# A change to a kernel

A Trainium2 kernel in Tile. Each change is traced through the code before it is run; then its result is given, and at the end why.

## The inputs

From the reference program:

~~~python
D_MODEL = 1024
BATCH = 1
SEQ = 1024
DEPTH = 1
DEC_BATCH = 8
DEC_SEQ = 1
PAST_LEN = 8192
PAGE_SIZE = 128
D_LRU = D_MODEL // 2
D_S5 = D_MODEL - D_LRU
D_MIX = D_LRU + D_S5
LRU_HEADS = 8
LRU_HEAD_DIM = D_LRU // LRU_HEADS
CONV_W = 4
LRU_C = 8.0
S5_GROUP = 16
S5_GROUPS = D_S5 // S5_GROUP
S5_STATE = 64
D_FF = int(math.ceil(8 * D_MODEL / 3 / 256)) * 256
EPS = 1e-6
DT_MIN = 1e-3
DT_MAX = 1e-1
kernel_name = 'hymba_rglru_s5_adaln_decode_step'
F32 = jnp.float32
_first_inputs = setup_inputs
_narrow_inputs = setup_inputs
~~~

The reference program's inputs, by name, type and shape:

~~~text
x_prompt: float32 [1, 1024, 1024]
x_sample: float32 [8, 1, 1024]
state_conv: float32 [1, 8, 3, 512]
state_lru: float32 [1, 8, 512]
state_s5_re: float32 [1, 8, 32, 64]
state_s5_im: float32 [1, 8, 32, 64]
c_prompt: float32 [1, 1024]
c_sample: float32 [8, 1024]
ada_w: float32 [1, 1024, 6144]
ada_b: float32 [1, 6144]
norm1_g: float32 [1, 1024]
w_in: float32 [1, 1024, 1536]
conv_w: float32 [1, 4, 512]
conv_b: float32 [1, 512]
lru_wa: float32 [1, 8, 64, 64]
lru_ba: float32 [1, 512]
lru_wx: float32 [1, 8, 64, 64]
lru_bx: float32 [1, 512]
lru_lambda: float32 [1, 512]
s5_lambda_re: float32 [1, 32, 64]
s5_lambda_im: float32 [1, 32, 64]
s5_log_dt: float32 [1, 32]
s5_b_re: float32 [1, 32, 64, 16]
s5_b_im: float32 [1, 32, 64, 16]
s5_c_re: float32 [1, 32, 16, 64]
s5_c_im: float32 [1, 32, 16, 64]
s5_d: float32 [1, 512]
s5_w_glu: float32 [1, 512, 1024]
g_lru_out: float32 [1, 512]
g_s5_out: float32 [1, 512]
w_out: float32 [1, 1024, 1024]
norm2_g: float32 [1, 1024]
ffn_w_gate: float32 [1, 1024, 2816]
ffn_w_up: float32 [1, 1024, 2816]
ffn_w_down: float32 [1, 2816, 1024]
final_norm_g: float32 [1024]
~~~

## The kernel

This version passes the check below. Parts that the changes do not touch are left out, as marked.

~~~python
import math
from contextlib import ExitStack
import concourse.bass as bass
import concourse.tile as tile
from concourse import mybir
from concourse.masks import make_identity
from concourse._compat import with_exitstack
F32 = mybir.dt.float32
F32R = mybir.dt.float32r
I32 = mybir.dt.int32
AF = mybir.ActivationFunctionType
ALU = mybir.AluOpType
PSUM = bass.MemoryType.PSUM
DRAM = bass.MemoryType.DRAM
P = 128
T = 1024
NS = 8
TT = T + NS
NC = 3
CW = TT // NC
D = 1024
DK = D // P
FF = 2816
NFF = FF // P
GROUPS = (6, 6, 6, 4)
EPS = 1e-6
MAGIC = 1.5 * 2.0 ** 23
LOG2E = 1.4426950408889634
LN2_HI = 0.693145751953125
LN2_LO = 1.42860677e-06
PI2_A = 6.28125
PI2_B = 1.9350051879882812e-03
PI2_C = 3.0198649e-07
PI_SAFE = 3.1415925
PACK = [
    ("ada_b", 48), ("n1", 8), ("n2", 8), ("nf", 8), ("cw", 16), ("cb", 4), ("ba", 4), ("bx", 4),
    ("lam", 4), ("gl", 4), ("gs", 4), ("lr", 16), ("li", 16), ("ldt", 16), ("dk", 8),
    ("cst", 96), ("l0", 32), ("h0r", 128), ("h0i", 128),
]
PACK_AT, _o = {}, 0
for _n, _w in PACK:
    PACK_AT[_n] = (_o, _w)
    _o += _w
PACK_W = _o
@with_exitstack
def body(ctx, tc, a, o, dbg=None):
    nc = tc.nc
# ... lines 48 to 54 stand in the diff
    dr = ctx.enter_context(tc.tile_pool(name="dr", bufs=1, space=DRAM))
    def tt(out, x, y, op, e=None):
        (e or V).tensor_tensor(out=out, in0=x, in1=y, op=op)
    def mul(out, x, y, e=None):
        tt(out, x, y, ALU.mult, e)
    def add(out, x, y, e=None):
        tt(out, x, y, ALU.add, e)
    def sub(out, x, y, e=None):
        tt(out, x, y, ALU.subtract, e)
    def ts(out, x, s1, op0, s2=None, op1=None, e=None):
        if op1 is None:
            (e or V).tensor_scalar(out=out, in0=x, scalar1=s1, scalar2=None, op0=op0)
        else:
            (e or V).tensor_scalar(out=out, in0=x, scalar1=s1, scalar2=s2, op0=op0, op1=op1)
    def stt(out, x, s, op0, y, op1):
        V.scalar_tensor_tensor(out=out, in0=x, scalar=s, in1=y, op0=op0, op1=op1)
    def f(name, w=TT, dt=F32):
        return fp.tile([P, w], dt, tag="F", name=name)
    hpool = []
    def chunk(name, w=CW):
        return hpool[0].tile([P, w], F32, tag="C", bufs=6, name=name)
    def small(name, pt=None):
        psm_t = (pt or psm).tile([P, 512], F32, tag="sm", name=name)
        return psm_t
    def split(hi, lo, src):
        S.activation(hi, src, AF.Copy)
        tt(lo, src, hi.bitcast(F32), ALU.subtract)
    pk = cp.tile([P, PACK_W], F32, name="pk")
    nc.sync.dma_start(out=pk, in_=a["pack"])
    def par(name):
        s, w = PACK_AT[name]
        return pk[:, s:s + w]
    ct = cp.tile([P, DK, 9], F32, name="ct")
    nc.sync.dma_start(out=ct, in_=a["ct"])
    xs = []
    for d in range(DK):
# ... lines 91 to 93 left out
    def load_w(src, name, n=1024, pool=None, tags=("wh", "wl")):
        wf = wp.tile([P, n], F32, tag="wf", bufs=3, name=f"wf_{name}")
        nc.sync.dma_start(out=wf, in_=src)
        q = pool or wp
        wh = q.tile([P, n], F32R, tag=tags[0], name=f"wh_{name}")
        wl = q.tile([P, n], F32R, tag=tags[1], name=f"wl_{name}")
        split(wh, wl, wf)
        return wh, wl
    ident = cp.tile([P, P], F32, name="ident")
# ... lines 103 to 109 left out
    sel = cp.tile([P, 16], F32, name="sel")
# ... lines 111 to 116 left out
    def mm3(ps, w, x, first, last):
        (wh, wl), (xh, xl) = w, x
        PE.matmul(ps, lhsT=wh, rhs=xh, start=first, stop=False)
        PE.matmul(ps, lhsT=wh, rhs=xl, start=False, stop=False)
        PE.matmul(ps, lhsT=wl, rhs=xh, start=False, stop=last)
    def cols(pair, c):
        return tuple(t[:, c * CW:(c + 1) * CW] for t in pair)
    def wcols(pair, k):
        return tuple(t[:, k * P:(k + 1) * P] for t in pair)
    def acc_bank(name):
        t = pm.tile([P, 512], F32, tag="mm", name=name)
        return t[:, 0:CW]
    def rstd(ss, n, name, dst, w=CW):
# ... lines 130 to 137 left out
        for c in range(0, k, 3):
            m = min(3, k - c)
            dg = (chunk if hpool else f)(f"dg_{name}{c}", 3 * P).rearrange("p (a b) -> p a b", a=3)[:, 0:m]
            tt(dg, ident.unsqueeze(1).to_broadcast([P, m, P]), r[:, c:c + m].unsqueeze(2).to_broadcast([P, m, P]), ALU.mult)
            e = min(w, (c + m) * P) - c * P
            pb = small(f"pb_{name}{c}")
            for i in range(m):
                o_ = i * P
                l = min(P, e - o_)
                PE.matmul(pb[:, o_:o_ + l], lhsT=ones, rhs=dg[:, i, P - l:], start=True, stop=True)
            S.activation(dst[:, c * P:c * P + e], pb[:, 0:e], AF.Copy)
    mod = cp.tile([P, 6, DK, 9], F32, name="mod")
    adab = par("ada_b").rearrange("p (a d) -> p a d", a=6)
    def ada_slice(pieces, part, d0, name, stage=None):
        pa = pad.tile([P, 512], F32, tag="pa", name=f"pa_{name}")
        for pc in range(2):
            if stage is None:
                wf = ad.tile([P, 4, 256], F32, tag="ad", name=f"ad_{name}_{pc}")
            else:
                wf = stage(f"ad_{name}_{pc}", 1024).rearrange("p (a b) -> p a b", a=4)
            nc.sync.dma_start(out=wf, in_=pieces[:, 4 * pc:4 * pc + 4])
            for st in range(4):
                PE.matmul(pa[32 * st:32 * st + 32, 0:256], lhsT=sct[:, 4 * pc + st], rhs=wf[:, st],
                          start=pc == 0, stop=pc == 1, tile_position=(0, 32 * st))
        sb = ad.tile([P, 256], F32, tag="adas", name=f"adas_{name}")
        S.activation(sb, pa[:, 0:256], AF.Copy)
        pt = small(f"pmod_{name}")
        for i in range(2):
            PE.matmul(pt[:, i * 16:i * 16 + 9], lhsT=sb[:, i * P:(i + 1) * P], rhs=sel[:, 0:9], start=True, stop=True)
        if part == 0:
            dst, b = mod[:, 0:2, d0], adab[:, 0:2, d0]
        else:
            dst, b = mod[:, part, d0:d0 + 2], adab[:, part, d0:d0 + 2]
        tt(dst, pt[:, 0:32].rearrange("p (a b) -> p a b", a=2)[:, :, 0:9], b.unsqueeze(2).to_broadcast([P, 2, 9]), ALU.add)
    rest = [(p, d) for p in (2, 4, 3, 5) for d in range(0, DK, 2)]
    def ada_rest(n):
        for _ in range(min(n, len(rest))):
            p, d = rest.pop(0)
# ... lines 176 to 369 stand in the diff
        if d == 0:
            S.activation(ss, xs[d], AF.Square)
        else:
            q = f(f"sq1_{d}")
            last_sq = S.activation(q, xs[d], AF.Square)
# ... lines 375 to 384 stand in the diff
        ts(n, n, MAGIC, ALU.subtract)
        stt(r, n, -LN2_HI, ALU.mult, x, ALU.add)
        stt(r, n, -LN2_LO, ALU.mult, r, ALU.add)
        ts(q, r, 1.0 / 5040, ALU.mult)
        for k in (720, 120, 24, 6, 2, 1):
            stt(q, q, 1.0 / k, ALU.add, r, ALU.mult)
        ts(n, n, -126.0, ALU.max, 127.0, ALU.min)
        e = tmp(w, I32)
        ts(e, n, 127.0, ALU.add, 2.0 ** 23, ALU.mult)
        stt(out, q, 1.0, ALU.add, e.bitcast(F32), ALU.mult)
    def cmul(or_, oi, ar, ai, br, bi, w, e=None):
        t1, t2, t3, t4 = tmp(w), tmp(w), tmp(w), tmp(w)
        shp = list(ar.shape)
        v = [t[:, :].rearrange("p (a b) -> p a b", b=shp[2]) if len(shp) == 3 else t for t in (t1, t2, t3, t4)]
        mul(v[0], ar, br, e)
        mul(v[1], ai, bi, e)
        mul(v[2], ar, bi, e)
        mul(v[3], ai, br, e)
        sub(or_, v[0], v[1], e)
        add(oi, v[2], v[3], e)
    lr, li = par("lr"), par("li")
    dt_ = cp.tile([P, 16], F32, name="dt_")
    acc_exp(dt_, par("ldt"), 16)
    x1 = tmp(16)
    mul(x1, lr, dt_)
    mag = cp.tile([P, 16], F32, name="mag")
    acc_exp(mag, x1, 16)
    th = tmp(16)
    mul(th, li, dt_)
    nn, rr, ra = tmp(16), tmp(16), tmp(16)
    ts(nn, th, 1.0 / (2 * math.pi), ALU.mult, MAGIC, ALU.add)
    ts(nn, nn, MAGIC, ALU.subtract)
    stt(rr, nn, -PI2_A, ALU.mult, th, ALU.add)
    stt(rr, nn, -PI2_B, ALU.mult, rr, ALU.add)
    stt(rr, nn, -PI2_C, ALU.mult, rr, ALU.add)
    ts(rr, rr, PI_SAFE, ALU.min, -PI_SAFE, ALU.max)
    stt(ra, rr, -1.0, ALU.mult, rr, ALU.max)
# ... lines 422 to 425 left out
    def unit(c_, s_):
        n1, n2 = tmp(16), tmp(16)
# ... lines 428 to 434 left out
    apw = cp.tile([P, 2, 16, 9], F32, name="apw")
    apr = cp.tile([P, 2, 16, 8], F32, name="apr")
# ... lines 437 to 439 left out
    mul(apw[:, 1, :, 1], cs[:, 1], mag)
    for m in (1, 2, 4):
        bc = [apw[:, ri, :, m:m + 1].to_broadcast([P, 16, m]) for ri in (0, 1)]
        cmul(apw[:, 0, :, m + 1:2 * m + 1], apw[:, 1, :, m + 1:2 * m + 1],
             apw[:, 0, :, 1:m + 1], apw[:, 1, :, 1:m + 1], bc[0], bc[1], 16 * m)
    for j in range(8):
        G.tensor_copy(apr[:, :, :, j], apw[:, :, :, 7 - j])
    den, q1, q2, nr = tmp(16), tmp(16), tmp(16), tmp(16)
# ... lines 448 to 450 left out
    V.reciprocal(den, den)
    abr, abi = apw[:, 0, :, 1], apw[:, 1, :, 1]
    ts(nr, abr, 1.0, ALU.subtract)
    fr, fi = cp.tile([P, 16], F32, name="fr"), cp.tile([P, 16], F32, name="fi")
    mul(q1, nr, lr)
    mul(q2, abi, li)
    add(fr, q1, q2)
    mul(fr, fr, den)
    mul(q1, abi, lr)
    mul(q2, nr, li)
    sub(fi, q1, q2)
    mul(fi, fi, den)
    mag8 = cp.tile([P, 16], F32, name="mag8")
    mul(mag8, mag, mag)
    mul(mag8, mag8, mag8)
    mul(mag8, mag8, mag8)
    e2 = cp.tile([P, 2, 16, 7], F32, name="e2")
    prev = (cs[:, 0], cs[:, 1])
    for k in range(10):
        if k < 2:
            nx = cp.tile([P, 2, 16], F32, name=f"rot{k}")
            cur = (nx[:, 0], nx[:, 1])
        elif k < 9:
            cur = (e2[:, 0, :, k - 2], e2[:, 1, :, k - 2])
        else:
            break
# ... lines 477 to 517 stand in the diff
    acc_exp(z, l1, 4)
    ts(l2, z, 2.0, ALU.add)
    V.reciprocal(l2, l2)
    mul(z, z, l2)
    mul(s2, z, z)
    ts(q, s2, 1.0 / 19, ALU.mult)
    for k in (17, 15, 13, 11, 9, 7, 5, 3):
        stt(q, q, 1.0 / k, ALU.add, s2, ALU.mult)
    stt(q, q, 1.0, ALU.add, z, ALU.mult)
    ts(l1, lam, 0.0, ALU.min, 8.0, ALU.mult)
    cl = cp.tile([P, 4], F32, name="cl")
# ... lines 529 to 534 stand in the diff
        w = load_w(a["w_in"][4 + m], f"in{4 + m}")
        lx = f(f"lx{m}")
        for c in range(NC):
            b = project(w, hn, DK, c, f"lx{m}")
            S.activation(lx[:, c * CW:(c + 1) * CW], b, AF.Copy)
        cw = [par("cw")[:, 4 * k + m:4 * k + m + 1] for k in range(4)]
        t = f(f"xc{m}")
        ts(t, lx, cw[3], ALU.mult, par("cb")[:, m:m + 1], ALU.add)
        for k in range(3):
            stt(t[:, 3 - k:T], lx[:, 0:T - 3 + k], cw[k], ALU.mult, t[:, 3 - k:T], ALU.add)
            stt(t[:, T:TT], cst[:, m, k], cw[k], ALU.mult, t[:, T:TT], ALU.add)
        xc.append(t)
        G.tensor_copy(ol[:, m, 0:3], lx[:, T - 3:T])
        G.tensor_copy(ol[:, m, 12:28], cst[:, m, 1:3].rearrange("p k b -> p (k b)"))
        G.tensor_copy(ol[:, m, 28:36], lx[:, T:TT])
        ada_rest(2)
    gt = []
    for m in range(4):
        w = load_w(a["w_in"][8 + m], f"in{8 + m}")
        t = f(f"gt{m}")
        for c in range(NC):
            b = project(w, hn, DK, c, f"gt{m}")
            S.activation(t[:, c * CW:(c + 1) * CW], b, AF.Gelu_apprx_tanh)
        gt.append(t)
        ada_rest(1)
    g2n = cp.tile([P, DK, 9], F32, name="g2n")
    for d in range(DK):
        ts(g2n[:, d], mod[:, 4, d], 1.0, ALU.add, par("n2")[:, d:d + 1], ALU.mult)
    hr = par("h0r").rearrange("p (q b) -> p q b", q=16)
    hi = par("h0i").rearrange("p (q b) -> p q b", q=16)
    ar = apw[:, 0, :, 1:2].to_broadcast([P, 16, 8])
    ai = apw[:, 1, :, 1:2].to_broadcast([P, 16, 8])
    w = [sp.tile([P, 4, 144], F32, tag="t4", bufs=4, name=f"sst{i}").rearrange("p a b -> p (a b)")[:, 0:128].rearrange("p (q b) -> p q b", q=16) for i in range(4)]
    mul(w[0], ar, hr, G)
    mul(w[1], ai, hi, G)
    mul(w[2], ar, hi, G)
    mul(w[3], ai, hr, G)
    sub(w[0], w[0], w[1], G)
    add(w[2], w[2], w[3], G)
    add(fin[:, 0, :, 1:9], w[0], vs[:, 0], G)
    add(fin[:, 1, :, 1:9], w[2], vs[:, 1], G)
    nc.sync.dma_start(out=o["o_s5"], in_=fin)
    s5ctx.close()
    hp = ctx.enter_context(tc.tile_pool(name="hp", bufs=14))
    hpool.append(hp)
    def h_(name, w=TT, dt=F32):
        return hp.tile([P, w], dt, tag="H", name=name)
    wf = wp.tile([P, 2, 4, P], F32, tag="wf", bufs=3, name="wabf")
    G.memset(wf, 0.0)
    for i, nm in enumerate(("wa", "wx")):
        for e in range(2):
            nc.sync.dma_start(out=wf[e * 64:(e + 1) * 64, i, :, e * 64:(e + 1) * 64], in_=a[nm][e])
    wabh = wp.tile([P, 2, 4, P], F32R, tag="wh", name="wabh")
    wabl = wp.tile([P, 2, 4, P], F32R, tag="wl", name="wabl")
    split(wabh, wabl, wf)
    gates = []
    for m in range(4):
        xh, xl = h_(f"xch{m}", dt=F32R), h_(f"xcl{m}", dt=F32R)
        split(xh, xl, xc[m])
        pair = []
        for nm, wi_, bias in (("r", 0, par("ba")), ("i", 1, par("bx"))):
            t = h_(f"{nm}{m}")
            for c in range(NC):
                b = acc_bank(f"{nm}{m}_{c}")
                mm3(b, (wabh[:, wi_, m], wabl[:, wi_, m]), cols((xh, xl), c), True, True)
                S.activation(t[:, c * CW:(c + 1) * CW], b, AF.Sigmoid, bias=bias[:, m:m + 1])
            pair.append(t)
        gates.append(pair)
    gy = [gy_load(f_) for f_ in range(4)]
    als = []
    for m in range(4):
# ... lines 606 to 608 left out
        S.activation(al, r, AF.Exp, scale=cl[:, m:m + 1])
        S.activation(r, r, AF.Tanh, scale=ncl[:, m:m + 1])
        asq = h_(f"asq{m}")
        mul(asq, al, al)
        stt(r, asq, 1.0, ALU.add, r, ALU.mult)
        als.append(al)
    l0 = par("l0").rearrange("p (m b) -> p m b", m=4)
# ... lines 616 to 621 left out
        V.tensor_tensor_scan(out=hs[:, 0:T], data0=als[m][:, 0:T], data1=i[:, 0:T], initial=0.0,
                             op0=ALU.mult, op1=ALU.add)
# ... lines 624 to 630 left out
    for m in range(4):
        w = load_w(a["w_glu"][m], f"glu{m}")
        t = f(f"s5o{m}")
        for c in range(NC):
            bb = project(tuple(x[:, 0:512] for x in w), gy, 4, c, f"zb{m}")
# ... lines 636 to 640 left out
    def half_norm(tiles, gain, name, alloc):
# ... lines 642 to 649 left out
        rb = h_(f"rb_{name}")
        rstd(ss, 512, name, rb, TT)
        out = []
        for m in range(4):
            stt(tiles[m], tiles[m], gain[:, m:m + 1], ALU.mult, rb, ALU.mult)
            hh, hl = f(f"{name}h{m}", dt=F32R), alloc(f"{name}l{m}", dt=F32R)
# ... lines 656 to 658 left out
    def gated_add(dst, b, part, m, c, src=None):
        src = dst if src is None else src
        s = c * CW
        n = min(CW, T - s)
        stt(dst[:, s:s + n], b[:, 0:n], mod[:, part, m, 0:1], ALU.mult, src[:, s:s + n], ALU.add)
        if n < CW:
            t = cp.tile([P, 8], F32, tag="gs", bufs=4, name=f"gs{part}_{m}_{dst_id[0]}")
            dst_id[0] += 1
            mul(t, b[:, n:CW], mod[:, part, m, 1:9])
            add(dst[:, T:TT], t, src[:, T:TT])
    dst_id = [0]
    mg_l = half_norm(lru, par("gl"), "ml", f)
    x32 = []
    for mp in range(4):
        w = load_w(a["w_out"][0, mp], f"ol{mp}")
        for i in range(2):
            m = 2 * mp + i
            x = f(f"xr{m}")
            nc.sync.dma_start(out=x, in_=a["xt"][m])
            x32.append(x)
            wm = tuple(t[:, 512 * i:512 * (i + 1)] for t in w)
            for c in range(NC):
                gated_add(x, project(wm, mg_l, 4, c, f"ol{m}"), 2, m, c)
    mg_s = half_norm(s5o, par("gs"), "ms", h_)
    wos = [load_w(a["w_out"][1, mp], f"os{mp}", pool=hp, tags=("H", "H")) for mp in range(4)]
    hn2 = []
    for c in range(NC):
        cc = slice(c * CW, (c + 1) * CW)
        ssc = chunk(f"ssc{c}")
        for m in range(DK):
            w = tuple(t[:, 512 * (m % 2):512 * (m % 2 + 1)] for t in wos[m // 2])
            gated_add(x32[m], project(w, mg_s, 4, c, f"os{m}"), 2, m, c)
            if m == 0:
                S.activation(ssc, x32[m][:, cc], AF.Square)
            else:
                q = chunk(f"sqc{c}_{m}")
                S.activation(q, x32[m][:, cc], AF.Square)
                add(ssc, ssc, q)
        hold = [(h_ if c == 2 and i > 3 else f)(f"h2_{c}_{i}", dt=F32R) for i in range(6)]
        at = [hold[i // 3][:, (i % 3) * CW:(i % 3 + 1) * CW] for i in range(16)]
        hn2.append([(at[2 * d], at[2 * d + 1]) for d in range(DK)])
        rb = chunk(f"rbc{c}")
        rstd(ssc, D, f"n2_{c}", rb)
        n = min(CW, T - c * CW)
        for d in range(DK):
            t = chunk(f"hnt{c}_{d}")
            mul(t, x32[d][:, cc], rb)
            ts(t[:, 0:n], t[:, 0:n], g2n[:, d, 0:1], ALU.mult, mod[:, 3, d, 0:1], ALU.add)
            if n < CW:
                mul(t[:, n:CW], t[:, n:CW], g2n[:, d, 1:9])
                add(t[:, n:CW], t[:, n:CW], mod[:, 3, d, 1:9])
            split(hn2[c][d][0], hn2[c][d][1], t)
    ff = 0
    for gi, ng in enumerate(GROUPS):
        hs_ = []
        for i in range(ng):
            wg = load_w(a["w_gu"][ff, 0], f"g{ff}")
            wu = load_w(a["w_gu"][ff, 1], f"u{ff}")
            hh, hl = h_(f"hh{ff}", dt=F32R), h_(f"hl{ff}", dt=F32R)
            for c in range(NC):
                cc = slice(c * CW, (c + 1) * CW)
                bg = project(wg, hn2[c], DK, c, f"fg{ff}", cut=False)
                bu = project(wu, hn2[c], DK, c, f"fu{ff}", cut=False)
                h = chunk(f"h{ff}_{c}")
                S.activation(h, bg, AF.Silu)
                mul(h, bu, h)
                split(hh[:, cc], hl[:, cc], h)
            hs_.append((hh, hl))
            ff += 1
        last = gi == len(GROUPS) - 1
        if not last:
            for m in range(DK):
                w = load_w(a[f"w_dn{gi}"][m], f"dn{gi}_{m}", n=ng * P)
                for c in range(NC):
                    gated_add(x32[m], project(w, hs_, ng, c, f"dn{gi}_{m}"), 5, m, c)
        else:
# ... lines 735 to 739 left out
            for c in range(NC):
# ... lines 741 to 750 left out
                rb = chunk(f"rbf{c}")
# ... lines 752 to 756 left out
def layout(inputs):
# ... lines 758 to 777 left out
    dk = np.zeros((4, 32, 8), np.float32)
# ... lines 779 to 794 left out
    bc = np.stack([b, c], 1).reshape(P, 2, 2, 4, 4, 16)
# ... lines 796 to 810 left out
    k0 = 0
# ... lines 812 to 819 left out
def unlayout(res):
# ... lines 821 to 831 left out
    st = s5.reshape(2, 64, 2, 16, 9).transpose(2, 4, 3, 0, 1).reshape(2, 9, 32, 64)
# ... lines 833 to 846 left out
~~~

## The check

Each version is built for the chip and then run in the instruction-level simulator with its race detector on. The run must end, and the outputs must be finite and agree with the reference within bounds. A version can fail by a data race, a semaphore race, a deadlock, NaN or inf, wrong values, a read of memory that it has not written, or a refusal by the build. The simulator fills memory that was never written with NaN and refuses most reads of bytes that still belong to an earlier tile. Tile gives a tile its slot at its first write; tiles of one tag take their slots in the order in which the code first writes them, while other ready work may be reordered; a deadlock over slots is found when the kernel is built.

## Change 1, to the kernel above

~~~diff
--- before.py
+++ after.py
@@ -48,7 +48,7 @@
     V, S, G, PE = nc.vector, nc.scalar, nc.gpsimd, nc.tensor
     cp = ctx.enter_context(tc.tile_pool(name="cp", bufs=1))
     wp = ctx.enter_context(tc.tile_pool(name="wp", bufs=2))
-    fp = ctx.enter_context(tc.tile_pool(name="fp", bufs=24))
+    fp = ctx.enter_context(tc.tile_pool(name="fp", bufs=23))
     pm = ctx.enter_context(tc.tile_pool(name="pm", bufs=5, space=PSUM))
     psm = ctx.enter_context(tc.tile_pool(name="psm", bufs=2, space=PSUM))
     pad = ctx.enter_context(tc.tile_pool(name="pad", bufs=1, space=PSUM))
@@ -176,194 +176,6 @@
             ada_slice(a["ada_r"][(p - 2) * 4 + d // 2], p, d, f"r{p}_{d}")
     s5ctx = ExitStack()
     ad = s5ctx.enter_context(tc.tile_pool(name="ad", bufs=2))
-    sp = s5ctx.enter_context(tc.tile_pool(name="sp", bufs=1))
-    sq = {}
-    def s5_params(f_):
-        q0 = 4 * f_
-        bc_ = sp.tile([P, 2, 2, 4, 16], F32, tag="bc", bufs=2, name=f"bc{f_}")
-        nc.sync.dma_start(out=bc_, in_=a["s5bc"][f_])
-        br, bi, cr, ci = bc_[:, 0, 0], bc_[:, 0, 1], bc_[:, 1, 0], bc_[:, 1, 1]
-        def t4(name, w=144):
-            return sp.tile([P, 4, 144], F32, tag="t4", bufs=4, name=f"{name}{f_}")
-        bb = sp.tile([P, 2, 4, 16], F32, tag="bb", bufs=2, name=f"bb{f_}")
-        bst = sp.tile([P, 8, 32], F32, tag="bst", bufs=1, name=f"bst{f_}")
-        G.memset(bst, 0.0)
-        frb = fr[:, q0:q0 + 4].unsqueeze(2).to_broadcast([P, 4, 16])
-        fib = fi[:, q0:q0 + 4].unsqueeze(2).to_broadcast([P, 4, 16])
-        w = [t4(f"bw{i}_") for i in range(4)]
-        mul(w[0][:, :, 0:16], frb, br)
-        mul(w[1][:, :, 0:16], fib, bi)
-        mul(w[2][:, :, 0:16], frb, bi)
-        mul(w[3][:, :, 0:16], fib, br)
-        sub(bb[:, 0], w[0][:, :, 0:16], w[1][:, :, 0:16])
-        add(bb[:, 1], w[2][:, :, 0:16], w[3][:, :, 0:16])
-        bv = bst.rearrange("p (q g) c -> p q g c", g=2)
-        for ri in range(2):
-            for g2 in range(2):
-                S.activation(bv[ri * 64:ri * 64 + 64, :, g2, 0:16], bb[g2 * 64:g2 * 64 + 64, ri], AF.Copy)
-        pb = sp.tile([P, 4, 2, 8, 16], F32, tag="pbr", bufs=1, name=f"pb{f_}")
-        arr = apr[:, 0, q0:q0 + 4].unsqueeze(3).to_broadcast([P, 4, 8, 16])
-        ari = apr[:, 1, q0:q0 + 4].unsqueeze(3).to_broadcast([P, 4, 8, 16])
-        bbr = bb[:, 0].unsqueeze(2).to_broadcast([P, 4, 8, 16])
-        bbi = bb[:, 1].unsqueeze(2).to_broadcast([P, 4, 8, 16])
-        w = [t4(f"pw{i}_") for i in range(4)]
-        wv = [t[:, :, 0:128].rearrange("p q (j c) -> p q j c", j=8) for t in w]
-        mul(wv[0], arr, bbr)
-        mul(wv[1], ari, bbi)
-        mul(wv[2], arr, bbi)
-        mul(wv[3], ari, bbr)
-        sub(pb[:, :, 0].rearrange("p q j c -> p q (j c)"), w[0][:, :, 0:128], w[1][:, :, 0:128])
-        add(pb[:, :, 1].rearrange("p q j c -> p q (j c)"), w[2][:, :, 0:128], w[3][:, :, 0:128])
-        pt_ = sp.tile([P, 4, 2, 2, 64], F32, tag="pst", bufs=2, name=f"pst{f_}")
-        for hq in range(2):
-            pp = small(f"ppt{f_}_{hq}")
-            for i in range(2):
-                for ri in range(2):
-                    PE.transpose(pp[:, (2 * i + ri) * P:(2 * i + ri + 1) * P],
-                                 pb[:, 2 * hq + i, ri].rearrange("p j c -> p (j c)"), ident)
-            for i in range(2):
-                S.activation(pt_[:, 2 * hq + i].rearrange("p g r n -> p r g n"),
-                             pp[:, 2 * i * P:2 * (i + 1) * P].rearrange("p (r g n) -> p r g n", r=2, g=2), AF.Copy)
-        w = [t4(f"cw{i}_") for i in range(4)]
-        wv = [t.rearrange("p q (j c) -> p q j c", j=9) for t in w]
-        awr = apw[:, 0, q0:q0 + 4].unsqueeze(3).to_broadcast([P, 4, 9, 16])
-        awi = apw[:, 1, q0:q0 + 4].unsqueeze(3).to_broadcast([P, 4, 9, 16])
-        crb = cr.unsqueeze(2).to_broadcast([P, 4, 9, 16])
-        cib = ci.unsqueeze(2).to_broadcast([P, 4, 9, 16])
-        mul(wv[0], awr, crb)
-        mul(wv[1], awi, cib)
-        mul(wv[2], awr, cib)
-        mul(wv[3], awi, crb)
-        ost = sp.tile([P, 8, 144], F32, tag="ost", bufs=2, name=f"ost{f_}")
-        ov = ost.rearrange("p (q g) k -> p q g k", g=2)
-        for g2 in range(2):
-            h = slice(g2 * 64, g2 * 64 + 64)
-            sub(ov[0:64, :, g2], w[0][h], w[1][h])
-            stt(ov[64:128, :, g2], w[2][h], -1.0, ALU.mult, w[3][h], ALU.subtract)
-        kp = small(f"kp{f_}")
-        for g in range(8):
-            st = g % 4
-            PE.matmul(kp[32 * st:32 * st + 32, (g // 4) * P:(g // 4 + 1) * P], lhsT=bst[:, g], rhs=ost[:, g, 0:128],
-                      start=True, stop=True, tile_position=(0, 32 * st))
-        kt = sp.tile([P, 2, P], F32, tag="kt", bufs=1, name=f"kt{f_}")
-        S.activation(kt.rearrange("p a k -> p (a k)"), kp[:, 0:2 * P], AF.Copy)
-        for i in range(2):
-            stt(kt[:, i, 0:16], sel, par("dk")[:, 2 * f_ + i:2 * f_ + i + 1], ALU.mult, kt[:, i, 0:16], ALU.add)
-        kd = dr.tile([2, 4, 16, P], F32, name=f"kd{f_}")
-        for st in range(4):
-            nc.sync.dma_start(out=kd[:, st].rearrange("a c k -> c a k"), in_=kt[32 * st:32 * st + 16])
-        tm = sp.tile([P, 8, P], F32, tag="tm", bufs=1, name=f"tm{f_}")
-        G.memset(tm, 0.0)
-        for j in range(8):
-            nc.sync.dma_start(out=tm[16 * j:16 * j + 16, :, 16 * j:],
-                        in_=kd.rearrange("a s c k -> c (a s) k")[:, :, 0:P - 16 * j])
-        et = sp.tile([P, 2, 4, P], F32, tag="et", bufs=2, name=f"et{f_}")
-        G.memset(et[:, 0, :, 0:1], 1.0)
-        G.memset(et[:, 1, :, 0:1], 0.0)
-        m = 1
-        for k in range(7):
-            er = e2[:, 0, q0:q0 + 4, k:k + 1].to_broadcast([P, 4, m])
-            ei = e2[:, 1, q0:q0 + 4, k:k + 1].to_broadcast([P, 4, m])
-            lo_, hi_ = et[:, :, :, 0:m], et[:, :, :, m:2 * m]
-            w = [sp.tile([P, 4, 144], F32, tag="t4", bufs=4, name=f"te{f_}_{k}_{i}")[:, :, 0:m] for i in range(4)]
-            mul(w[0], lo_[:, 0], er, G)
-            mul(w[1], lo_[:, 1], ei, G)
-            mul(w[2], lo_[:, 0], ei, G)
-            mul(w[3], lo_[:, 1], er, G)
-            sub(hi_[:, 0], w[0], w[1], G)
-            add(hi_[:, 1], w[2], w[3], G)
-            m *= 2
-        sq[f_] = dict(pst=pt_, ost=ost, tm=tm, et=et)
-    h0s = sp.tile([P, 32, 8], F32, name="h0s")
-    nc.sync.dma_start(out=h0s, in_=a["h0s"])
-    vs = sp.tile([P, 2, 16, 8], F32, name="vs")
-    fin = sp.tile([P, 2, 16, 9], F32, name="fin")
-    yd = [dr.tile([8, P, P], F32, name=f"yd{i}") for i in range(4)]
-    ysd = [dr.tile([P, 8], F32, name=f"ysd{i}") for i in range(4)]
-    def s5_run(f_, banks):
-        q0, pr = 4 * f_, sq[f_]
-        up = f(f"up{f_}")
-        uv = up[:, 0:T].rearrange("p (j k) -> p k j", j=8)
-        kk = CW // 8
-        for c in range(NC):
-            n = min((c + 1) * kk, P) - c * kk
-            S.activation(uv[:, c * kk:c * kk + n], banks[c][:, 0:8 * n].rearrange("p (k j) -> p k j", j=8), AF.Copy)
-        S.activation(up[:, T:TT], banks[2][:, CW - 8:CW], AF.Copy)
-        ud = dr.tile([8, P, P], F32, name=f"ud{f_}")
-        usd = dr.tile([P, 8], F32, name=f"usd{f_}")
-        nc.sync.dma_start(out=ud.rearrange("j p k -> p j k"), in_=up[:, 0:T].rearrange("p (j k) -> p j k", j=8))
-        nc.sync.dma_start(out=usd, in_=up[:, T:TT])
-        u = sp.tile([P, 8, 144], F32, tag="u", bufs=1, name=f"u{f_}")
-        G.memset(u[:, :, 0:8], 0.0)
-        G.memset(u[:, :, 136:144], 0.0)
-        nc.sync.dma_start(out=u[:, :, 8:136], in_=ud.rearrange("j (c g) k -> (j c) g k", g=8))
-        nc.sync.dma_start(out=u[112:128, :, 0:8], in_=usd.rearrange("(c g) b -> c g b", g=8))
-        nc.sync.dma_start(out=u[0:16, :, 136:144], in_=usd.rearrange("(c g) b -> c g b", g=8))
-        vt = sp.tile([P, 2, 4, 136], F32, tag="vt", bufs=1, name=f"vt{f_}")
-        for q in range(4):
-            pv = small(f"pv{f_}_{q}")
-            for g2 in range(2):
-                PE.matmul(pv[:, g2 * 136:g2 * 136 + 136], lhsT=pr["pst"][:, q, g2].rearrange("p r n -> p (r n)"),
-                          rhs=u[:, 2 * q + g2, 0:136], start=True, stop=True)
-            for g2 in range(2):
-                for ri in range(2):
-                    S.activation(vt[g2 * 64:g2 * 64 + 64, ri, q], pv[ri * 64:ri * 64 + 64, g2 * 136:g2 * 136 + 136],
-                                 AF.Copy)
-        S.activation(vs[:, :, q0:q0 + 4], vt[:, :, :, 0:8], AF.Copy)
-        et = pr["et"]
-        def t4(name):
-            return sp.tile([P, 4, 144], F32, tag="t4", bufs=4, name=f"{name}{f_}")[:, :, 0:P]
-        w = [t4(f"rw{i}_") for i in range(4)]
-        vr, vi = vt[:, 0, :, 8:136], vt[:, 1, :, 8:136]
-        mul(w[0], et[:, 0], vr)
-        mul(w[1], et[:, 1], vi)
-        mul(w[2], et[:, 0], vi)
-        mul(w[3], et[:, 1], vr)
-        add(vr, w[0], w[1])
-        sub(vi, w[2], w[3])
-        for ri in range(2):
-            for q in range(4):
-                x_ = vt[:, ri, q, 8:136]
-                V.tensor_tensor_scan(out=x_, data0=mag8[:, q0 + q:q0 + q + 1].to_broadcast([P, P]), data1=x_,
-                                     initial=0.0, op0=ALU.mult, op1=ALU.add)
-        w = [t4(f"dw{i}_") for i in range(4)]
-        mul(w[0], et[:, 0], vr)
-        mul(w[1], et[:, 1], vi)
-        mul(w[2], et[:, 0], vi)
-        mul(w[3], et[:, 1], vr)
-        xt_ = sp.tile([P, 8, 136], F32, tag="pbr", bufs=1, name=f"xt{f_}")
-        G.memset(xt_[:, :, 0:1], 0.0)
-        G.tensor_copy(xt_[:, :, P:136], h0s[:, 8 * f_:8 * f_ + 8])
-        xv = xt_.rearrange("p (q g) k -> p q g k", g=2)
-        for g2 in range(2):
-            h = slice(g2 * 64, g2 * 64 + 64)
-            sub(xv[0:64, :, g2, 1:P], w[0][h, :, 0:P - 1], w[1][h, :, 0:P - 1])
-            add(xv[64:128, :, g2, 1:P], w[2][h, :, 0:P - 1], w[3][h, :, 0:P - 1])
-        sub(fin[:, 0, q0:q0 + 4, 0:1], w[0][:, :, P - 1:P], w[1][:, :, P - 1:P])
-        add(fin[:, 1, q0:q0 + 4, 0:1], w[2][:, :, P - 1:P], w[3][:, :, P - 1:P])
-        yg = sp.tile([P, 8, 136], F32, tag="vt", bufs=1, name=f"yg{f_}")
-        for g0 in range(0, 8, 3):
-            n = min(3, 8 - g0)
-            py = small(f"py{f_}_{g0}")
-            for i in range(n):
-                g = g0 + i
-                PE.matmul(py[:, i * 136:i * 136 + 136], lhsT=pr["ost"][:, g, 16:144], rhs=xt_[:, g], start=True, stop=False)
-                PE.matmul(py[:, i * 136:i * 136 + 136], lhsT=pr["tm"][:, g], rhs=u[:, g, 8:144], start=False, stop=True)
-            S.activation(yg[:, g0:g0 + n].rearrange("p g k -> p (g k)"), py[:, 0:n * 136], AF.Gelu_apprx_tanh)
-        nc.sync.dma_start(out=yd[f_].rearrange("j (c g) k -> (j c) g k", g=8), in_=yg[:, :, 0:P])
-        nc.sync.dma_start(out=ysd[f_].rearrange("(c g) b -> c g b", g=8), in_=yg[0:16, :, P:136])
-    def gy_load(f_):
-        gy = f(f"gy{f_}")
-        nc.sync.dma_start(out=gy[:, 0:T].rearrange("p (j k) -> p j k", j=8), in_=yd[f_].rearrange("j p k -> p j k"))
-        nc.sync.dma_start(out=gy[:, T:TT], in_=ysd[f_])
-        gh, gl_ = f(f"gyh{f_}", dt=F32R), f(f"gyl{f_}", dt=F32R)
-        gv = gy[:, 0:T].rearrange("p (j k) -> p k j", j=8)
-        hv = gh[:, 0:T].rearrange("p (k j) -> p k j", j=8)
-        lv = gl_[:, 0:T].rearrange("p (k j) -> p k j", j=8)
-        S.activation(hv, gv, AF.Copy)
-        tt(lv, gv, hv.bitcast(F32), ALU.subtract)
-        split(gh[:, T:TT], gl_[:, T:TT], gy[:, T:TT])
-        return gh, gl_
     w0 = load_w(a["w_in"][0], "in0")
     ss = f("ss1")
     for d in range(DK):
@@ -375,10 +187,12 @@
             add(ss, ss, q)
     rb = f("rb1")
     rstd(ss, D, "n1", rb, TT)
+    tctx = ExitStack()
+    tp = tctx.enter_context(tc.tile_pool(name="tp", bufs=10))
     tmpc = [0]
     def tmp(w, dt=F32):
         tmpc[0] += 1
-        return sp.tile([P, w], dt, tag=f"tmp{w}", bufs=10 if w <= 16 else 4, name=f"tmp{w}_{tmpc[0]}")
+        return tp.tile([P, w], dt, tag=f"tmp{w}", bufs=10 if w <= 16 else 4, name=f"tmp{w}_{tmpc[0]}")
     def acc_exp(out, x, w):
         n, r, q = tmp(w), tmp(w), tmp(w)
         ts(n, x, LOG2E, ALU.mult, MAGIC, ALU.add)
@@ -477,41 +291,6 @@
         cmul(cur[0], cur[1], prev[0], prev[1], prev[0], prev[1], 16)
         unit(cur[0], cur[1])
         prev = cur
-    g1 = cp.tile([P, DK, 9], F32, name="g1")
-    hn = []
-    early = [(0, 0), (0, 1), (0, 2), (1, 0), (1, 1)]
-    banks = {mc: acc_bank(f"u{mc[0]}_{mc[1]}") for mc in early}
-    for d in range(DK):
-        ada_slice(a["ada_s"][d], 0, d, f"s{d}", f)
-        if d == 0:
-            w1 = load_w(a["w_in"][1], "in1")
-        ts(g1[:, d], mod[:, 1, d], 1.0, ALU.add, par("n1")[:, d:d + 1], ALU.mult)
-        x = xs[d]
-        mul(x, x, rb)
-        ts(x[:, 0:T], x[:, 0:T], g1[:, d, 0:1], ALU.mult, mod[:, 0, d, 0:1], ALU.add)
-        mul(x[:, T:TT], x[:, T:TT], g1[:, d, 1:9], G)
-        add(x[:, T:TT], x[:, T:TT], mod[:, 0, d, 1:9], G)
-        hh, hl = f(f"hnh{d}", dt=F32R), f(f"hnl{d}", dt=F32R)
-        split(hh, hl, x)
-        hn.append((hh, hl))
-        for m, c in early:
-            mm3(banks[m, c], wcols((w0, w1)[m], d), cols((hh, hl), c), d == 0, d == DK - 1)
-    def project(w, xin, nk, c, name, cut=True):
-        b = acc_bank(f"{name}_{c}")
-        for k in range(nk):
-            mm3(b, wcols(w, k), cols(xin[k], c) if cut else xin[k], k == 0, k == nk - 1)
-        return b
-    banks[1, 2] = project(w1, hn, DK, 2, "u1")
-    s5_params(0)
-    s5_run(0, [banks[0, c] for c in range(NC)])
-    s5_params(1)
-    s5_run(1, [banks[1, c] for c in range(NC)])
-    for m in (2, 3):
-        w = load_w(a["w_in"][m], f"in{m}")
-        bs = [project(w, hn, DK, c, f"u{m}") for c in range(NC)]
-        s5_params(m)
-        s5_run(m, bs)
-        ada_rest(2)
     lam = par("lam")
     l1, l2, z, s2, q = tmp(4), tmp(4), tmp(4), tmp(4), tmp(4)
     stt(l1, lam, -1.0, ALU.mult, lam, ALU.min)
@@ -529,6 +308,254 @@
     ncl = cp.tile([P, 4], F32, name="ncl")
     stt(cl, q, -16.0, ALU.mult, l1, ALU.add)
     ts(ncl, cl, -1.0, ALU.mult)
+    tctx.close()
+    g1 = cp.tile([P, DK, 9], F32, name="g1")
+    hn = []
+    early = [(0, 0), (0, 1), (0, 2), (1, 0), (1, 1)]
+    banks = {mc: acc_bank(f"u{mc[0]}_{mc[1]}") for mc in early}
+    def slice_in(d):
+        ada_slice(a["ada_s"][d], 0, d, f"s{d}", f)
+        ts(g1[:, d], mod[:, 1, d], 1.0, ALU.add, par("n1")[:, d:d + 1], ALU.mult)
+    def norm_in(d):
+        x = xs[d]
+        mul(x, x, rb)
+        ts(x[:, 0:T], x[:, 0:T], g1[:, d, 0:1], ALU.mult, mod[:, 0, d, 0:1], ALU.add)
+        mul(x[:, T:TT], x[:, T:TT], g1[:, d, 1:9], G)
+        add(x[:, T:TT], x[:, T:TT], mod[:, 0, d, 1:9], G)
+        hh, hl = f(f"hnh{d}", dt=F32R), f(f"hnl{d}", dt=F32R)
+        split(hh, hl, x)
+        hn.append((hh, hl))
+    for d in range(2):
+        slice_in(d)
+    norm_in(0)
+    w1 = load_w(a["w_in"][1], "in1")
+    for d in range(DK):
+        if d + 2 < DK:
+            slice_in(d + 2)
+        if d + 1 < DK:
+            norm_in(d + 1)
+        for m, c in early:
+            mm3(banks[m, c], wcols((w0, w1)[m], d), cols(hn[d], c), d == 0, d == DK - 1)
+    def project(w, xin, nk, c, name, cut=True):
+        b = acc_bank(f"{name}_{c}")
+        for k in range(nk):
+            mm3(b, wcols(w, k), cols(xin[k], c) if cut else xin[k], k == 0, k == nk - 1)
+        return b
+    sq = {}
+    sp = s5ctx.enter_context(tc.tile_pool(name="sp", bufs=1))
+    etb = sp.tile([P, 2, 16, 16], F32, name="etb")
+    eta = sp.tile([P, 2, 16, 8], F32, name="eta")
+    for tab, k0, n in ((etb, 0, 4), (eta, 4, 3)):
+        G.memset(tab[:, 0, :, 0:1], 1.0)
+        G.memset(tab[:, 1, :, 0:1], 0.0)
+        m = 1
+        for k in range(n):
+            er = e2[:, 0, :, k0 + k:k0 + k + 1].to_broadcast([P, 16, m])
+            ei = e2[:, 1, :, k0 + k:k0 + k + 1].to_broadcast([P, 16, m])
+            w = [sp.tile([P, 4, 144], F32, tag="t4", bufs=4, name=f"te{k0}_{k}_{i}").rearrange("p a b -> p (a b)")[:, 0:16 * m]
+                 .rearrange("p (q m) -> p q m", q=16) for i in range(2)]
+            lo_, hi_ = tab[:, :, :, 0:m], tab[:, :, :, m:2 * m]
+            mul(hi_[:, 0], lo_[:, 0], er, G)
+            mul(w[0], lo_[:, 1], ei, G)
+            mul(hi_[:, 1], lo_[:, 0], ei, G)
+            mul(w[1], lo_[:, 1], er, G)
+            sub(hi_[:, 0], hi_[:, 0], w[0], G)
+            add(hi_[:, 1], hi_[:, 1], w[1], G)
+            m *= 2
+    def s5_params(f_):
+        q0 = 4 * f_
+        bc_ = sp.tile([P, 2, 2, 4, 16], F32, tag="bc", bufs=1, name=f"bc{f_}")
+        nc.sync.dma_start(out=bc_, in_=a["s5bc"][f_])
+        br, bi, cr, ci = bc_[:, 0, 0], bc_[:, 0, 1], bc_[:, 1, 0], bc_[:, 1, 1]
+        def t4(name, w=144):
+            return sp.tile([P, 4, 144], F32, tag="t4", bufs=4, name=f"{name}{f_}")
+        def tpl(name):
+            t = sp.tile([P, 4, P], F32, tag="tpl", bufs=2, name=f"{name}{f_}")
+            return t.rearrange("p q (a b) -> p q a b", b=16)
+        bb = sp.tile([P, 2, 4, 16], F32, tag="bb", bufs=2, name=f"bb{f_}")
+        bst = sp.tile([P, 8, 32], F32, tag="bst", bufs=1, name=f"bst{f_}")
+        G.memset(bst, 0.0)
+        frb = fr[:, q0:q0 + 4].unsqueeze(2).to_broadcast([P, 4, 16])
+        fib = fi[:, q0:q0 + 4].unsqueeze(2).to_broadcast([P, 4, 16])
+        w = [t4(f"bw{i}_") for i in range(4)]
+        mul(w[0][:, :, 0:16], frb, br)
+        mul(w[1][:, :, 0:16], fib, bi)
+        mul(w[2][:, :, 0:16], frb, bi)
+        mul(w[3][:, :, 0:16], fib, br)
+        sub(bb[:, 0], w[0][:, :, 0:16], w[1][:, :, 0:16])
+        add(bb[:, 1], w[2][:, :, 0:16], w[3][:, :, 0:16])
+        bv = bst.rearrange("p (q g) c -> p q g c", g=2)
+        for ri in range(2):
+            for g2 in range(2):
+                S.activation(bv[ri * 64:ri * 64 + 64, :, g2, 0:16], bb[g2 * 64:g2 * 64 + 64, ri], AF.Copy)
+        pb = sp.tile([P, 4, 2, 8, 16], F32, tag="pbr", bufs=1, name=f"pb{f_}")
+        arr = apr[:, 0, q0:q0 + 4].unsqueeze(3).to_broadcast([P, 4, 8, 16])
+        ari = apr[:, 1, q0:q0 + 4].unsqueeze(3).to_broadcast([P, 4, 8, 16])
+        bbr = bb[:, 0].unsqueeze(2).to_broadcast([P, 4, 8, 16])
+        bbi = bb[:, 1].unsqueeze(2).to_broadcast([P, 4, 8, 16])
+        w = [tpl(f"pw{i}_") for i in range(2)]
+        mul(pb[:, :, 0], arr, bbr, G)
+        mul(w[0], ari, bbi, G)
+        mul(pb[:, :, 1], arr, bbi, G)
+        mul(w[1], ari, bbr, G)
+        sub(pb[:, :, 0], pb[:, :, 0], w[0], G)
+        add(pb[:, :, 1], pb[:, :, 1], w[1], G)
+        pt_ = sp.tile([P, 4, 2, 2, 64], F32, tag="pst", bufs=2, name=f"pst{f_}")
+        for hq in range(2):
+            pp = small(f"ppt{f_}_{hq}")
+            for i in range(2):
+                for ri in range(2):
+                    PE.transpose(pp[:, (2 * i + ri) * P:(2 * i + ri + 1) * P],
+                                 pb[:, 2 * hq + i, ri].rearrange("p j c -> p (j c)"), ident)
+            for i in range(2):
+                S.activation(pt_[:, 2 * hq + i].rearrange("p g r n -> p r g n"),
+                             pp[:, 2 * i * P:2 * (i + 1) * P].rearrange("p (r g n) -> p r g n", r=2, g=2), AF.Copy)
+        w = [t4(f"cw{i}_") for i in range(4)]
+        wv = [t.rearrange("p q (j c) -> p q j c", j=9) for t in w]
+        awr = apw[:, 0, q0:q0 + 4].unsqueeze(3).to_broadcast([P, 4, 9, 16])
+        awi = apw[:, 1, q0:q0 + 4].unsqueeze(3).to_broadcast([P, 4, 9, 16])
+        crb = cr.unsqueeze(2).to_broadcast([P, 4, 9, 16])
+        cib = ci.unsqueeze(2).to_broadcast([P, 4, 9, 16])
+        mul(wv[0], awr, crb)
+        mul(wv[1], awi, cib)
+        mul(wv[2], awr, cib)
+        mul(wv[3], awi, crb)
+        ost = sp.tile([P, 8, 144], F32, tag="ost", bufs=2, name=f"ost{f_}")
+        ov = ost.rearrange("p (q g) k -> p q g k", g=2)
+        for g2 in range(2):
+            h = slice(g2 * 64, g2 * 64 + 64)
+            sub(ov[0:64, :, g2], w[0][h], w[1][h])
+            stt(ov[64:128, :, g2], w[2][h], -1.0, ALU.mult, w[3][h], ALU.subtract)
+        kp = small(f"kp{f_}")
+        for g in range(8):
+            st = g % 4
+            PE.matmul(kp[32 * st:32 * st + 32, (g // 4) * P:(g // 4 + 1) * P], lhsT=bst[:, g], rhs=ost[:, g, 0:128],
+                      start=True, stop=True, tile_position=(0, 32 * st))
+        kt = sp.tile([P, 2, P], F32, tag="kt", bufs=1, name=f"kt{f_}")
+        S.activation(kt.rearrange("p a k -> p (a k)"), kp[:, 0:2 * P], AF.Copy)
+        for i in range(2):
+            stt(kt[:, i, 0:16], sel, par("dk")[:, 2 * f_ + i:2 * f_ + i + 1], ALU.mult, kt[:, i, 0:16], ALU.add)
+        kd = dr.tile([2, 4, 16, P], F32, name=f"kd{f_}")
+        for st in range(4):
+            nc.sync.dma_start(out=kd[:, st].rearrange("a c k -> c a k"), in_=kt[32 * st:32 * st + 16])
+        tm = sp.tile([P, 8, P], F32, tag="tm", bufs=1, name=f"tm{f_}")
+        G.memset(tm, 0.0)
+        for j in range(8):
+            nc.sync.dma_start(out=tm[16 * j:16 * j + 16, :, 16 * j:],
+                        in_=kd.rearrange("a s c k -> c (a s) k")[:, :, 0:P - 16 * j])
+        et = sp.tile([P, 2, 4, P], F32, tag="et", bufs=1, name=f"et{f_}")
+        ev = et.rearrange("p r q (a b) -> p r q a b", b=16)
+        A = [eta[:, i, q0:q0 + 4].unsqueeze(3).to_broadcast([P, 4, 8, 16]) for i in range(2)]
+        B = [etb[:, i, q0:q0 + 4].unsqueeze(2).to_broadcast([P, 4, 8, 16]) for i in range(2)]
+        w = [tpl(f"ew{i}_") for i in range(2)]
+        mul(ev[:, 0], A[0], B[0], G)
+        mul(w[0], A[1], B[1], G)
+        mul(ev[:, 1], A[0], B[1], G)
+        mul(w[1], A[1], B[0], G)
+        sub(ev[:, 0], ev[:, 0], w[0], G)
+        add(ev[:, 1], ev[:, 1], w[1], G)
+        sq[f_] = dict(pst=pt_, ost=ost, tm=tm, et=et)
+    h0s = sp.tile([P, 32, 8], F32, name="h0s")
+    nc.sync.dma_start(out=h0s, in_=a["h0s"])
+    vs = sp.tile([P, 2, 16, 8], F32, name="vs")
+    fin = sp.tile([P, 2, 16, 9], F32, name="fin")
+    yd = [dr.tile([8, P, P], F32, name=f"yd{i}") for i in range(4)]
+    ysd = [dr.tile([P, 8], F32, name=f"ysd{i}") for i in range(4)]
+    def s5_run(f_, banks):
+        q0, pr = 4 * f_, sq[f_]
+        up = f(f"up{f_}")
+        uv = up[:, 0:T].rearrange("p (j k) -> p k j", j=8)
+        kk = CW // 8
+        for c in range(NC):
+            n = min((c + 1) * kk, P) - c * kk
+            S.activation(uv[:, c * kk:c * kk + n], banks[c][:, 0:8 * n].rearrange("p (k j) -> p k j", j=8), AF.Copy)
+        S.activation(up[:, T:TT], banks[2][:, CW - 8:CW], AF.Copy)
+        ud = dr.tile([8, P, P], F32, name=f"ud{f_}")
+        usd = dr.tile([P, 8], F32, name=f"usd{f_}")
+        nc.sync.dma_start(out=ud.rearrange("j p k -> p j k"), in_=up[:, 0:T].rearrange("p (j k) -> p j k", j=8))
+        nc.sync.dma_start(out=usd, in_=up[:, T:TT])
+        u = sp.tile([P, 8, 144], F32, tag="u", bufs=1, name=f"u{f_}")
+        G.memset(u[:, :, 0:8], 0.0)
+        G.memset(u[:, :, 136:144], 0.0)
+        nc.sync.dma_start(out=u[:, :, 8:136], in_=ud.rearrange("j (c g) k -> (j c) g k", g=8))
+        nc.sync.dma_start(out=u[112:128, :, 0:8], in_=usd.rearrange("(c g) b -> c g b", g=8))
+        nc.sync.dma_start(out=u[0:16, :, 136:144], in_=usd.rearrange("(c g) b -> c g b", g=8))
+        vt = sp.tile([P, 2, 4, 136], F32, tag="vt", bufs=1, name=f"vt{f_}")
+        for q in range(4):
+            pv = small(f"pv{f_}_{q}")
+            for g2 in range(2):
+                PE.matmul(pv[:, g2 * 136:g2 * 136 + 136], lhsT=pr["pst"][:, q, g2].rearrange("p r n -> p (r n)"),
+                          rhs=u[:, 2 * q + g2, 0:136], start=True, stop=True)
+            for g2 in range(2):
+                for ri in range(2):
+                    S.activation(vt[g2 * 64:g2 * 64 + 64, ri, q], pv[ri * 64:ri * 64 + 64, g2 * 136:g2 * 136 + 136],
+                                 AF.Copy)
+        S.activation(vs[:, :, q0:q0 + 4], vt[:, :, :, 0:8], AF.Copy)
+        et = pr["et"]
+        def t4(name):
+            return sp.tile([P, 4, 144], F32, tag="t4", bufs=4, name=f"{name}{f_}")[:, :, 0:P]
+        w = [t4(f"rw{i}_") for i in range(4)]
+        vr, vi = vt[:, 0, :, 8:136], vt[:, 1, :, 8:136]
+        mul(w[0], et[:, 0], vr)
+        mul(w[1], et[:, 1], vi)
+        mul(w[2], et[:, 0], vi)
+        mul(w[3], et[:, 1], vr)
+        add(vr, w[0], w[1])
+        sub(vi, w[2], w[3])
+        for ri in range(2):
+            for q in range(4):
+                x_ = vt[:, ri, q, 8:136]
+                V.tensor_tensor_scan(out=x_, data0=mag8[:, q0 + q:q0 + q + 1].to_broadcast([P, P]), data1=x_,
+                                     initial=0.0, op0=ALU.mult, op1=ALU.add)
+        w = [t4(f"dw{i}_") for i in range(4)]
+        mul(w[0], et[:, 0], vr)
+        mul(w[1], et[:, 1], vi)
+        mul(w[2], et[:, 0], vi)
+        mul(w[3], et[:, 1], vr)
+        xt_ = sp.tile([P, 8, 136], F32, tag="pbr", bufs=1, name=f"xt{f_}")
+        G.memset(xt_[:, :, 0:1], 0.0)
+        G.tensor_copy(xt_[:, :, P:136], h0s[:, 8 * f_:8 * f_ + 8])
+        xv = xt_.rearrange("p (q g) k -> p q g k", g=2)
+        for g2 in range(2):
+            h = slice(g2 * 64, g2 * 64 + 64)
+            sub(xv[0:64, :, g2, 1:P], w[0][h, :, 0:P - 1], w[1][h, :, 0:P - 1])
+            add(xv[64:128, :, g2, 1:P], w[2][h, :, 0:P - 1], w[3][h, :, 0:P - 1])
+        sub(fin[:, 0, q0:q0 + 4, 0:1], w[0][:, :, P - 1:P], w[1][:, :, P - 1:P])
+        add(fin[:, 1, q0:q0 + 4, 0:1], w[2][:, :, P - 1:P], w[3][:, :, P - 1:P])
+        yg = sp.tile([P, 8, 136], F32, tag="vt", bufs=1, name=f"yg{f_}")
+        for g0 in range(0, 8, 3):
+            n = min(3, 8 - g0)
+            py = small(f"py{f_}_{g0}")
+            for i in range(n):
+                g = g0 + i
+                PE.matmul(py[:, i * 136:i * 136 + 136], lhsT=pr["ost"][:, g, 16:144], rhs=xt_[:, g], start=True, stop=False)
+                PE.matmul(py[:, i * 136:i * 136 + 136], lhsT=pr["tm"][:, g], rhs=u[:, g, 8:144], start=False, stop=True)
+            S.activation(yg[:, g0:g0 + n].rearrange("p g k -> p (g k)"), py[:, 0:n * 136], AF.Gelu_apprx_tanh)
+        nc.sync.dma_start(out=yd[f_].rearrange("j (c g) k -> (j c) g k", g=8), in_=yg[:, :, 0:P])
+        nc.sync.dma_start(out=ysd[f_].rearrange("(c g) b -> c g b", g=8), in_=yg[0:16, :, P:136])
+    def gy_load(f_):
+        gy = f(f"gy{f_}")
+        nc.sync.dma_start(out=gy[:, 0:T].rearrange("p (j k) -> p j k", j=8), in_=yd[f_].rearrange("j p k -> p j k"))
+        nc.sync.dma_start(out=gy[:, T:TT], in_=ysd[f_])
+        gh, gl_ = f(f"gyh{f_}", dt=F32R), f(f"gyl{f_}", dt=F32R)
+        gv = gy[:, 0:T].rearrange("p (j k) -> p k j", j=8)
+        hv = gh[:, 0:T].rearrange("p (k j) -> p k j", j=8)
+        lv = gl_[:, 0:T].rearrange("p (k j) -> p k j", j=8)
+        S.activation(hv, gv, AF.Copy)
+        tt(lv, gv, hv.bitcast(F32), ALU.subtract)
+        split(gh[:, T:TT], gl_[:, T:TT], gy[:, T:TT])
+        return gh, gl_
+    banks[1, 2] = project(w1, hn, DK, 2, "u1")
+    s5_params(0)
+    s5_run(0, [banks[0, c] for c in range(NC)])
+    s5_params(1)
+    s5_run(1, [banks[1, c] for c in range(NC)])
+    for m in (2, 3):
+        w = load_w(a["w_in"][m], f"in{m}")
+        bs = [project(w, hn, DK, c, f"u{m}") for c in range(NC)]
+        s5_params(m)
+        s5_run(m, bs)
+        ada_rest(2)
     xc, ol = [], cp.tile([P, 4, 36], F32, name="ol")
     cst = par("cst").rearrange("p (m k b) -> p m k b", m=4, k=3)
     for m in range(4):
~~~

### Trace

1. Hunks in diff order.
 - `fp` goes from `bufs=24` to `bufs=23`; this is tag "F", 1032 fp32 or 4128 B per slot.
 - The early `sp` pool and the old `s5_params`, `s5_run` and `gy_load` are removed from before the norm.
 - New pool `tp`; `tmp` tiles move from `sp` to `tp`.
 - The old `g1`/`hn`/`project`/s5 loop is removed from its place, so the `lam` block now follows the rotation powers directly.
 - Added: `tctx.close()`, then the software-pipelined `slice_in`/`norm_in` loop with `w1` loaded before it, then `sp` with `etb` and `eta`. `s5_params` returns with `bc` and `et` at one buffer, tag `tpl` at two, and `pb`/`et` products on GpSimd. The s5 calls follow.

2. Does closing `tp` strand a temporary? The users of `tmp` are `acc_exp`, `cmul`, `unit` and the `lam` block, all before `tctx.close()`. What survives in the printed lines is in `cp`: `dt_`, `mag`, `apw`, `apr`, `fr`, `fi`, `mag8`, `e2`, `cl`, `ncl`. The allocation of `cs` is in omitted lines, but its printed reads are all before the close. Pools open as `ad`, `tp`, close `tp`, open `sp`, which nests. No fault here.

3. Pipelined norm. `slice_in(0)` and `slice_in(1)` write `mod[:, 0:2, 0]` and `mod[:, 0:2, 1]`, then `g1`. `norm_in(0)` appends `hn[0]`.
 - Trip d=0: `slice_in(2)`, `norm_in(1)`, matmuls on `hn[0]`.
 - Trip d=3: `slice_in(5)`, `norm_in(4)`, matmuls on `hn[3]`.
 - Trip d=6: no slice, `norm_in(7)`, matmuls on `hn[6]`.
 - Trip d=7: only matmuls on `hn[7]`, stop set.
 Each `g1[:, d]` and `mod[:, 0, d]` is written before `norm_in(d)` reads it. The five accumulating groups hold five `pm` banks, one each, while the slices use `pad` and `psm`: 5+2+1=8 banks. No group's start flag falls into another group's bank. Closed.

4. Power tables. `etb` takes k=0..3: widths m=1,2,4,8 fill 16 entries. `eta` takes k=4,5,6: widths 1,2,4 fill 8. Entry (a,b) of `ev` is `eta[a]*etb[b]`, exponent 16a+b, covering 0..127 as the old seven doublings did. The real part is A0·B0 − A1·B1 and the imaginary part A0·B1 + A1·B0; signs agree. In the doubling, `lo_` and `hi_` are disjoint columns, and `hi_` is written before the subtraction reads it. All operands are SBUF, so GpSimd may read them. The Trainium skill (GPSIMD reference) warns that consecutive Pool instructions are not a barrier between Q7 cores when one reads partitions another core wrote; here each output partition reads the same partition, so that case does not arise, and Tile records the dependencies as well.

5. `pb` in place: `mul(pb[:, :, 0], arr, bbr, G)`, `w[0]` = ari·bbi, then subtract; `pb[:, :, 1]` = arr·bbi, plus `w[1]` = ari·bbr. These are the values of the removed lines. `tpl` is asked for in pairs, with two buffers; the `pw` pair ends before the `ew` pair needs slots. Closed.

6. One-buffer `et` and `bc`: calls run `s5_params(0)`, `s5_run(0)`, `s5_params(1)`, `s5_run(1)`, and so on. The last reads of `et0` are the `dw` products in run 0, which need nothing from params 1. The slot frees and `et1` proceeds.

7. Space. `fp` loses 4128 B, `et` 4096 B and `bc` 1024 B; `tpl` adds 4096 B, `etb` 2048 B and `eta` 1024 B, a fall of 2080 B before counting the temporaries that left `sp`. `tp` closes before `sp` opens. Growth is negative.

8. Does tag "F" still fit with 23 slots around `gt`? `hn` holds 16, `xc` 4, `gt0..gt2` 3: 23 live. `gt3` is the 24th. Its first write is the Gelu activation of bank c=0, but the matmuls for c=1 and c=2 write other `pm` banks, of which there are five, and do not need `gt3`. Once they finish, `hn` is released and `gt3` gets a slot. This point can resolve, since other ready work may be reordered past the blocked write.

9. Does "F" fit in the FFN stage? `x = f(f"xr{m}")` for eight m gives 8 live tiles. Each x32 is read by `gated_add(x32[m], project(w, hs_, ...), 5, m, c)` after the FFN's first group, so none is released earlier. The hold tiles are `(h_ if c == 2 and i > 3 else f)` for i in range(6).
 - c=0: i=0..5 in F, 6 tiles, all used because `at` reaches `hold[5]` at i=15. Live 8+6=14.
 - c=1: 6 more, live 20.
 - c=2: i=0..3 in F, i=4,5 in H. `h2_2_0`, `h2_2_1`, `h2_2_2` bring the count to 23, and `h2_2_3` is the 24th.

10. Can any of those 23 be released before `h2_2_3` is first written? It holds `at[9..11]` and is first written by `split(hn2[2][4][1]...)` at d=4, which is `at[9]`. The c=0 and c=1 holds are read by `project(wg, hn2[c], ...)` in every group, up to the last of 22 ff trips. That ff loop also reads `hn2[2]`, and for ff=0, c=2 the k=4 matmul needs `at[9]`. `h2_2_0..2` are read by the same c=2 matmuls through the last ff. So all 23 slots wait on work that itself waits on `h2_2_3`: a cycle.

11. Does step 8's way out apply here? There, all remaining readers of `hn` could run without the new tile. Here the final readers of the holders are FFN matmuls after ff=0, c=2 and x32 updates downstream of it. Reordering offers nothing. The four `mgs` F tiles from `half_norm` are still live before c=2's projections finish; their release only brings the demand down to 24, which matched the old `bufs=24` exactly.

12. Weighing. The new arithmetic, table lifetimes and norm pipeline all close. The one fault is the slot demand of 24 against 23 in tag "F", present on every schedule and independent of the left-out lines. A deadlock over slots is found when the kernel is built, so the forecast is that the build will report the cycle before any value is computed.

Verdict before the run: it deadlocks (chance of passing: 3 in 100).

### Result

The version deadlocked.

~~~text
DeadlockException: Deadlock detected!
Tile wh_g1_4971 (needed by I-4973, InstActivation from kernel.py::80) is waiting for a slot of tag 'wh' of pool 'wp' (bufs=2); all of that tag's slots are held by wh_g0_4792, wh_u0_4798.
Tile wf_u2_5154 (needed by I-5155, InstDMACopy from kernel.py::96) is waiting for a slot of tag 'wf' of pool 'wp' (bufs=3); all of that tag's slots are held by wf_g1_4969, wf_g2_5148, wf_u1_4975.
Tile h2_2_3_4716 (needed by I-4768, InstTensorTensor from kernel.py::57) is waiting for a slot of tag 'F' of pool 'fp' (bufs=23); all of that tag's slots are held by h2_0_0_4297, h2_0_1_4298, h2_0_2_4299, h2_0_3_4300, h2_0_4_4301, h2_0_5_4302, h2_1_0_4493, h2_1_1_4494, h2_1_2_4495, h2_1_3_4496, h2_1_4_4497, h2_1_5_4498, h2_2_0_4713, h2_2_1_4714, h2_2_2_4715, xr0_3678, xr1_3725, xr2_3778, xr3_3825, xr4_3878, xr5_3925, xr6_3978, xr7_4025.
If the tiles on a line above must be live at the same time, raise bufs= for their tag or give some of them another tag.
  line 870, in kernel: with tile.TileContext(nc) as tc:
~~~

## Trying a fix

Steps 9 to 11 found this fault: tag 'F' has bufs=23, the message lists `xr0` to `xr7`, twelve holds of c=0 and c=1, and `h2_2_0` to `h2_2_2`, and `h2_2_3` is the 24th. Tag "H" has no spare: two c=2 holds plus twelve `hh`/`hl` fill its 14, so here `fp` regains its slot.

~~~diff
--- before.py
+++ after.py
@@ -49,5 +49,5 @@
     cp = ctx.enter_context(tc.tile_pool(name="cp", bufs=1))
     wp = ctx.enter_context(tc.tile_pool(name="wp", bufs=2))
-    fp = ctx.enter_context(tc.tile_pool(name="fp", bufs=23))
+    fp = ctx.enter_context(tc.tile_pool(name="fp", bufs=24))
     pm = ctx.enter_context(tc.tile_pool(name="pm", bufs=5, space=PSUM))
     psm = ctx.enter_context(tc.tile_pool(name="psm", bufs=2, space=PSUM))
~~~

Slot 24 takes `h2_2_3`, so the FFN can go on; the `wh` and `wf` waits are downstream. The risk is space: with `fp` restored, the named `sp` changes add 2048 B per partition. The temporaries that left `sp` took at least 640+160+512+1024 = 2336 B, and `tp` closes before `sp` opens, so the peak stays below the passing version's by 288 B or more. A later value fault or race that the build error hid is the remaining risk. Chance of passing: 90 in 100.

The patched version passed the check.

The run confirms that the patched version builds and passes at `bufs=24`, the space included; it was not run on a chip. The patch cures the fault for the check and adds no order. It gives up the change's saving of one 4128 B slot in `fp`. Moving `h2_2_3` to tag "H" with one more `hp` slot is another place to mend.

## Why change 1 failed

The rule that decides is that a slot stays held until its tile's last accessor has run, so when all of a tag's slots are held, a tile whose first write every holder's last read waits for, by data or through slots of other tags, can never get one. It comes from the build's message and the code. The first kernel had the same `hold` line, protected by `bufs=24`: eight `xr` tiles and sixteen hold tiles fit exactly.

On a chip. The build stops while the instructions are being ordered, so no program exists and nothing reaches a chip.

The trace in hindsight. Steps 9 and 10 decided it; their count 8+6+6+3 = 23 and the 24th tile match the message. Step 7's total recounts to −4128−4096−1024+4096+2048+1024 = −2080; with the slot restored, as in the patched version, it is +2048 before the temporaries that left `sp`.

One sentence of step 11 is loose, without harm to the verdict. It says that the release of the four F tiles of `mg_s` brings the demand down to 24. That holds for the final demand of eight `xr` tiles and sixteen hold tiles, but not for the tiles that are live together at the moment of release. Before that release the count is already 8+12+4 = 24, so the last c=1 hold tile can wait for the c=2 projections, which do not need it. The release brings the count to 20, and the four c=2 hold tiles then raise it to 24 again.

The failed build settles step 8's doubt about `gt3`: it got past it to the FFN stage with 23 slots. Step 2 could not see where `cs` is allocated, and rested on its printed reads, which all come before the close. Its list of the users of `tmp` is incomplete: the body also calls `tmp` directly for `x1`, `th`, `nn`, `rr`, `ra`, `den`, `q1`, `q2` and `nr`. Their printed uses also come before the close, so its conclusion stands. The failed build computed no value, so it does not test the values of the tables and the pipelined norm, but the patched version carries those lines and passed.

To carry over. When a change lowers the `bufs` of a shared tag, recount the tiles live together at every later stage that uses the tag, even in code the diff leaves alone. For the first tile over the count, ask whether any holder's last reader can run without it.
